# A change to a kernel

A Trainium2 kernel in Tile. Each change is traced through the code before it is run; then its result is given, and at the end why.

## The inputs

From the reference program:

~~~python
D_MODEL = 1024
BATCH = 1
SEQ = 512
DEPTH = 2
N_MIXERS = 2
N_LAYERS_A = (DEPTH + 1) // 2
N_LAYERS_B = DEPTH // 2
MLA_HEADS = 8
QK_NOPE = 128
QK_ROPE = 64
V_DIM = 128
Q_LORA = 384
KV_LORA = 256
ROPE_THETA = 10000.0
SWA_HEADS = 16
SWA_KV_HEADS = 4
SWA_HEAD_DIM = 64
WINDOW = 128
D_FF = 4 * D_MODEL
BLOCK_Q = 128
EPS = 1e-6
DEPTH_2 = 1
HEAD_DIM = 64
HEADS_PER_GROUP = 4
DILATED_GROUPS = ((128, 1), (512, 4), (2048, 16))
N_GROUPS = len(DILATED_GROUPS)
N_ATTN_HEADS = N_GROUPS * HEADS_PER_GROUP
ATTN_WIDTH = N_ATTN_HEADS * HEAD_DIM
ATTN_OUT_WIDTH = HEADS_PER_GROUP * HEAD_DIM
ROT_DIM = HEAD_DIM // 4
ROPE_THETA_2 = 500000.0
BLOCK = 128
POOL_WINDOWS = (2, 4, 8, 16)
POOL_GROUP_WIDTH = 128
POOL_WIDTH = len(POOL_WINDOWS) * POOL_GROUP_WIDTH
N_BRANCHES = 2
IN_WIDTH = 3 * ATTN_WIDTH + POOL_WIDTH + N_BRANCHES * D_MODEL
D_FF_2 = 2816
RMS_EPS = 1e-6
_drawn_inputs = setup_inputs
def setup_inputs(seed=0):
    out = dict(first_inputs(seed))
    for name, value in second_inputs(seed + 1).items():
        if name != "x":
            out[name + "_2"] = value
    return out
def setup_inputs(seed=0):
    import zlib
    import numpy as np
    out = dict(_drawn_inputs(seed))
    spreads = {}
    factors = {'g_mix': 5.706,
     'mla_g_q': 8.0,
     'mla_g_kv': 8.0,
     'swa_b_qkv': 8.0,
     'swa_sinks': 15.22,
     'swa_b_o': 8.0,
     'ffn1_norm_2': 6.457,
     'mix_norm_2': 6.213,
     'pool_scale_2': 18.306,
     'ffn2_norm_2': 25.495,
     'final_norm_2': 7.423}
    for name, (base, spread) in spreads.items():
        noise = np.random.default_rng([zlib.crc32(name.encode()), seed]).standard_normal(out[name].shape)
        drawn = base * np.exp(spread * noise) if base else spread * noise
        out[name] = __import__('jax').numpy.asarray(drawn.astype(out[name].dtype))
    for name, factor in factors.items():
        out[name] = (out[name] * factor).astype(out[name].dtype)
    return out
~~~

## The kernel

This version passes the check below. Parts that the changes do not touch are left out, as marked.

~~~python
from contextlib import ExitStack
import numpy as np
import concourse.bass as bass
import concourse.tile as tile
from concourse import mybir
from concourse._compat import with_exitstack
F32 = mybir.dt.float32
F32R = mybir.dt.float32r
I32 = mybir.dt.int32
AF = mybir.ActivationFunctionType
ALU = mybir.AluOpType
PSUM = bass.MemoryType.PSUM
T = 512
D = 1024
ND = D // 128
NB = T // 128
EPS = 1e-6
FULL = slice(0, T)
HALVES = (slice(0, T // 2), slice(T // 2, T))
# ... lines 20 to 22 left out
MLA_SCALE = 192.0 ** -0.5
POOL_WINDOWS = (2, 4, 8, 16)
RESIDUES = (1, 4, 4)
FF1_GROUPS = (8, 8, 8, 4, 4)
FF2_GROUPS = (6, 6, 6, 4)
_COLS = [
    ("b_ada", 96), ("g_mix", 16), ("g_mlp", 16), ("g_q", 3), ("g_kv", 2),
# ... lines 30 to 32 left out
_AT = {}
# ... lines 34 to 39 left out
    return t if r == 1 else t.rearrange("p (l r) -> p l r", r=r)
def _strided(t, r):
    return t if r == 1 else t.rearrange("p (r l) -> p l r", r=r)
def _tokens(t, b, r):
    if r == 1:
        return t[:, b * 128:b * 128 + 128]
    return t.rearrange("p (l r) -> p r l", r=r)[:, b]
class _Kernel:
    def __init__(self, ctx, tc, a, out, probe=None):
        self.nc, self.tc, self.a, self.out = tc.nc, tc, a, out
        self.sb = ctx.enter_context(tc.tile_pool(name="sb", bufs=1))
# ... lines 51 to 57 stand in the diff
        self.gains = {}
        self.weight_low = tc.nc.gpsimd
        self.bg = []
        self.jobs = []
    def tile(self, tag, shape=(128, T), dtype=F32, bufs=None):
        self.n += 1
        return self.sb.tile(list(shape), dtype, name=f"{tag}_{self.n}", tag=tag, bufs=bufs or self.bufs.get(tag, 1))
    def const(self, name, shape, dtype=F32):
        return self.sb.tile(list(shape), dtype, name=name, tag=name, bufs=1)
    def psum(self, tag, shape=(128, T)):
        self.n += 1
        return self.ps.tile(list(shape), F32, name=f"{tag}_{self.n}", tag=tag, bufs=2)
    def col(self, name, i=0, n=1):
        lo = _AT[name][0] + i
        return self.cols[:, lo:lo + n]
    def high(self, h, v, scale=None):
        if scale is None:
            self.nc.scalar.copy(h, v)
        else:
            self.nc.scalar.activation(h, v, AF.Copy, scale=scale)
    def low(self, l, v, h):
        self.nc.vector.tensor_tensor(out=l, in0=v, in1=h.bitcast(F32), op=ALU.subtract)
    def split(self, h, l, v):
        self.high(h, v)
        self.low(l, v, h)
    def pair(self, tag, shape=(128, T)):
        return self.tile(tag, shape, F32R), self.tile(tag, shape, F32R)
    def fpair(self, i):
        return self.pair("HA" if i < 5 else "HB")
# ... lines 87 to 95 stand in the diff
        self.high(h, w)
        self.weight_low.tensor_tensor(out=l, in0=w, in1=h.bitcast(F32), op=ALU.subtract)
        return h, l
    def weight(self, src, k, c=128):
        return self.wsplit(self.load(src, k, c), (k, c))
    def mm(self, out, lhsT, rhs, start, stop):
        self.nc.tensor.matmul(out, lhsT, rhs, start=start, stop=stop, skip_group_check=True)
    def mm3(self, out, wpair, xpair, start, stop):
        (wh, wl), (xh, xl) = wpair, xpair
        self.mm(out, wh, xh, start, False)
        self.mm(out, wh, xl, False, False)
        self.mm(out, wl, xh, False, stop)
    def product(self, out, w, xs, sl=FULL):
        n = len(xs)
        for k, (xh, xl) in enumerate(xs):
            self.mm3(out[:, sl], (w[0][:, k], w[1][:, k]), (xh[:, sl], xl[:, sl]), k == 0, k == n - 1)
    def products(self, todo, xs, halves):
        ws = [(self.weight(*src), self.psum(tag)) for src, tag in todo]
        for sl in HALVES if halves else (FULL,):
            for w, ps in ws:
                self.product(ps, w, xs, sl)
        return [ps for _, ps in ws]
    def push(self, job, first=False):
        self.jobs.insert(0 if first else len(self.jobs), job)
        return job
    def feed(self, n):
        while n and self.jobs:
            if next(self.jobs[0], None) is None:
                self.jobs.pop(0)
            else:
                n -= 1
    def until(self, job):
        while job in self.jobs:
            self.feed(1)
    def product_job(self, src, xs, done, tag="mm"):
        w = self.weight(src, len(xs))
        ps = self.psum(tag)
        for k, x in enumerate(xs):
            self.mm3(ps, (w[0][:, k], w[1][:, k]), x, k == 0, k == len(xs) - 1)
# ... lines 135 to 137 left out
    def partial_job(self, src, xs, js, update, tag="mm"):
        n = len(xs)
        for j in js:
            h, l = self.weight(src[j], n, 1024 // n)
            for c in range(8 // n):
                ps = self.psum(tag)
                cs = slice(c * 128, c * 128 + 128)
# ... lines 145 to 149 left out
    def rsqrt(self, v, n):
        nc = self.nc
        y = self.tile("nr_y", (128, 8), bufs=2)[:, :n]
        t = self.tile("nr_t", (128, 8))[:, :n]
        nc.vector.tensor_scalar(out=t.bitcast(I32), in0=v.bitcast(I32), scalar1=1, scalar2=None, op0=ALU.logical_shift_right)
        nc.vector.tensor_scalar(out=y.bitcast(I32), in0=t.bitcast(I32), scalar1=-1, scalar2=0x5F3759DF, op0=ALU.mult, op1=ALU.add)
        for _ in range(3):
            nc.vector.scalar_tensor_tensor(out=t, in0=y, scalar=-0.5, in1=y, op0=ALU.mult, op1=ALU.mult)
            nc.vector.tensor_tensor(out=t, in0=t, in1=v, op=ALU.mult)
            self.newton = nc.vector.scalar_tensor_tensor(out=y, in0=t, scalar=1.5, in1=y, op0=ALU.add, op1=ALU.mult)
        return y
    def square_sum(self, xs, sl=FULL, scale=None, tag="t1"):
# ... lines 162 to 164 left out
        for i, x in enumerate(xs):
            q = s if i == 0 else self.tile("t0")[:, :w]
            nc.scalar.activation(q, x[:, sl], AF.Square, scale=1.0 if scale is None else scale[:, i:i + 1])
            if i:
                nc.vector.tensor_tensor(out=s, in0=s, in1=q, op=ALU.add)
        return s
    def columns(self, s):
        ps = self.psum("aux")
        nb = s.shape[1] // 128
        for b in range(nb):
            self.mm(ps[:, b:b + 1], s[:, b * 128:b * 128 + 128], self.ones, True, True)
        return ps[:, :nb]
    def rms(self, sums, n):
        w = sums.shape[1]
        v = self.tile("nr_v", (128, 8))[:, :w]
        self.nc.vector.tensor_scalar(out=v, in0=sums, scalar1=1.0 / n, scalar2=EPS, op0=ALU.mult, op1=ALU.add)
        return self.rsqrt(v, w)
    def norm(self, xs, n, sl=FULL):
        return self.rms(self.columns(self.square_sum(xs, sl)), n)
    def spread(self, r, nb, rows=128):
        ps = self.psum("aux")
        for b in range(nb):
            self.nc.tensor.transpose(ps[:rows, b * 128:(b + 1) * 128], r[:, b:b + 1].to_broadcast([128, rows]), self.ident)
        return ps[:rows, :nb * 128]
# ... lines 189 to 218 stand in the diff
        return self.mod[layer][:, j:j + 1]
    def modulated(self, i, layer, which, rsb, out, sl=FULL):
        nc = self.nc
        key = layer, which, i
        if key not in self.gains:
            g = self.tile("G", (128, 1), bufs=10)
            gname = "g_mix" if which == 1 else "g_mlp"
            nc.vector.scalar_tensor_tensor(
                out=g, in0=self.mods(layer, f"sc{which}", i), scalar=1.0, in1=self.col(gname, layer * 8 + i),
                op0=ALU.add, op1=ALU.mult,
            )
            self.gains[key] = g
        sh = self.mods(layer, f"sh{which}", i)
        t = self.tile("t2")[:, :sl.stop - sl.start]
# ... lines 233 to 235 left out
        nc.vector.scalar_tensor_tensor(out=l, in0=t, scalar=sh, in1=h.bitcast(F32), op0=ALU.add, op1=ALU.subtract)
    def gained(self, i, gain, out, sl=FULL):
        h, l, x = out[0][:, sl], out[1][:, sl], self.x[i][:, sl]
        self.high(h, x, scale=gain)
        self.nc.vector.scalar_tensor_tensor(out=l, in0=x, scalar=gain, in1=h.bitcast(F32), op0=ALU.mult, op1=ALU.subtract)
    def mod_norm(self, layer, which):
        hs = []
        def step(sl):
            if not hs:
                hs.extend(self.fpair(i) for i in range(ND))
            rsb = self.spread(self.norm(self.x, D, sl), 2)
            for i in range(ND):
                self.modulated(i, layer, which, rsb, hs[i], sl)
        return hs, step
    def setup(self):
# ... lines 251 to 253 left out
        self.cond = self.tile("cond", (128, D))
        nc.sync.dma_start(self.cond, a["c"].partition_broadcast(128))
# ... lines 256 to 266 left out
        self.ada_ws = []
        self.bg = [(0, j + i) for i in range(8) for j in (8, 0)]
        self.ada_ahead(2)
        self.ident = self.const("ident", (128, 128))
        nc.sync.dma_start(self.ident, a["ident"])
        self.pos = self.tile("M3", (128, T // 2), I32)
        for h, sl in enumerate(HALVES):
            nc.sync.dma_start(self.pos[h * 64:h * 64 + 64], a["positions"][sl].partition_broadcast(64))
        self.mask = self.const("mask", (128, T))
    def rope_tables(self):
        nc = self.nc
        g = nc.vector
        ang, k, t = (self.tile("M3", (128, T // 2)) for _ in range(3))
        g.tensor_copy(ang, self.pos)
        g.tensor_scalar(out=ang, in0=ang, scalar1=self.col("inv_freq"), scalar2=None, op0=ALU.mult)
        magic = 1.5 * 2.0 ** 23
        two_pi = 2.0 * np.pi
        c1 = 6.28125
        c2 = float(np.float32(np.round((two_pi - c1) * 2 ** 21) / 2 ** 21))
        c3 = float(np.float32(two_pi - c1 - c2))
        g.tensor_scalar(out=k, in0=ang, scalar1=1.0 / two_pi, scalar2=magic, op0=ALU.mult, op1=ALU.add)
        r = ang
        for c in (c1, c2, c3):
            g.tensor_scalar(out=t, in0=k, scalar1=magic, scalar2=-c, op0=ALU.subtract, op1=ALU.mult)
            g.tensor_tensor(out=r, in0=r, in1=t, op=ALU.add)
        pi = float(np.nextafter(np.float32(np.pi), np.float32(0)))
        def wrap(v, sign):
            g.tensor_scalar(out=t, in0=v, scalar1=sign * pi, scalar2=-sign * two_pi, op0=ALU.is_gt if sign > 0 else ALU.is_lt, op1=ALU.mult)
            g.tensor_tensor(out=v, in0=v, in1=t, op=ALU.add)
        wrap(r, 1)
        wrap(r, -1)
        q = k
        g.tensor_scalar(out=q, in0=r, scalar1=float(np.pi / 2), scalar2=None, op0=ALU.add)
        wrap(q, 1)
        for v in (r, q):
            g.tensor_scalar(out=v, in0=v, scalar1=pi, scalar2=-pi, op0=ALU.min, op1=ALU.max)
        self.cos, self.sin = self.tile("tab"), self.tile("tab")
        for out, v, scale in ((self.sin, r, self.col("sin_sign")[0:64]), (self.cos, q, 1.0)):
            for h, sl in enumerate(HALVES):
                rows = slice(h * 64, h * 64 + 64)
# ... lines 307 to 320 stand in the diff
            self.high(t[own], v[own])
            self.low(t[other], v[own], t[own])
        return t0, t1
    def heads(self, v, tag, r=1):
        h, l = self.pair(tag)
        s = _natural(v, r)
        self.high(_strided(h, r), s)
        self.low(_strided(l, r), s, _strided(h, r))
        return h, l
    def scores(self, out, q, k, e, qs, ks):
        rows = slice(e * 64, e * 64 + 64)
        (qh, ql), (kh, kl) = q, k
        self.mm(out, qh[rows, qs], kh[rows, ks], True, False)
        self.mm(out, qh[rows, qs], kl[rows, ks], False, False)
        self.mm(out, ql[rows, qs], kh[rows, ks], False, True)
    def mla(self):
        nc, a = self.nc, self.a
        r = self.norm(self.x, D)
# ... lines 339 to 361 stand in the diff
        self.bg += [(1, j) for j in range(48)]
        def squares(ps):
            s = self.tile("t1")
            for i, p in enumerate(ps):
                q = s if i == 0 else self.tile("t0")
                nc.scalar.activation(q, p, AF.Square)
# ... lines 368 to 394 stand in the diff
            self.split(h, l, ps)
            return h, l
        def gated(n, ps, sl):
            self.add(n, ps[:, sl], sl, self.mods(0, "gt1", n))
        o = []
        ws, qr, vs, parts = {}, {}, {}, {}
        def turned(p):
            w = self.weight(a["mla_uqr"][p], 3)
            ps = self.psum("mm")
            for k in range(3):
                self.mm3(ps, (w[0][:, k], w[1][:, k]), cq[k], k == 0, k == 2)
# ... lines 406 to 416 stand in the diff
                    ps = self.psum("mm", (128, 2, 256))
# ... lines 418 to 424 stand in the diff
                vs[p].append((vh[:, b % 2], vl[:, b % 2]))
                if b % 2:
                    self.split(vh, vl, ps)
# ... lines 428 to 436 stand in the diff
                self.mm3(ps, (h[:, k, cs], l[:, k, cs]), x, k == 0, k == len(xs) - 1)
# ... lines 438 to 491 stand in the diff
            self.mm(ps[:, :n], qn[0][:, qs], kn[0][:, :n], True, False)
            self.mm(ps[:, :n], qn[0][:, qs], kn[1][:, :n], False, False)
            self.mm(ps[:, :n], qn[1][:, qs], kn[0][:, :n], False, False)
            self.mm(ps[:, :n], qr[:, qs], krp[0][:, :n], False, False)
            self.mm(ps[:, :n], qr[:, qs], krp[1][:, :n], False, True)
            s, m = self.tile("t1"), nm[:, i:i + 1]
            nc.vector.tensor_tensor_reduce(
                out=s[:, :n], in0=ps[:, :n], in1=self.mask[:, 384 - i * 128:512], scale=scales[:, i:i + 1],
# ... lines 500 to 526 stand in the diff
        rb = self.tile("t2")
        nc.scalar.copy(rb, self.spread(rw, NB))
        ops = self.psum("acc")
        for j in range(NB):
            n = T - j * 128
            at = (0, 0, 0, 384)[j]
            ph, pl = parts[(0, 1, 2, 1)[j]]
            self.mm3(ops[:, j * 128:], v[j], (ph[:, at:at + n], pl[:, at:at + n]), j == 0, j == NB - 1)
        nc.vector.tensor_tensor(out=rb, in0=ops, in1=rb, op=ALU.mult)
        h, l = self.pair("M1")
        self.split(h, l, rb)
        return h, l
    def partial(self, src, xs, js, update):
        n = len(xs)
        for j in js:
            h, l = self.weight(src[j], n, 1024 // n)
            for c in range(8 // n):
                ps = self.psum("acc")
                cs = slice(c * 128, c * 128 + 128)
                self.product(ps, (h[:, :, cs], l[:, :, cs]), xs)
                update(j * (8 // n) + c, ps, FULL)
    def tail(self, src, xs, update, after):
        self.weight_low = self.nc.vector
        ws = []
        k = len(xs)
        for j in range(k):
            if j < 3:
                h, l = self.weight(src[j], k, 1024 // k)
                ws += [(h[:, :, c:c + 128], l[:, :, c:c + 128]) for c in range(0, 1024 // k, 128)]
            else:
                w = self.load(src[j], 4, 256)
                for c in range(2):
                    h, l = self.tile("ph", (128, 4, 128), F32R), self.tile("pl", (128, 4, 128), F32R)
                    self.split(h, l, w[:, :, c * 128:c * 128 + 128])
                    ws.append((h, l))
        for sl in HALVES:
            for n in range(ND):
                ps = self.psum("acc")
                self.product(ps, ws[n], xs, sl)
                update(n, ps, sl)
            after(sl)
    def add(self, n, y, sl, gate):
        x = self.x[n][:, sl]
        self.nc.vector.scalar_tensor_tensor(out=x, in0=y, scalar=gate, in1=x, op0=ALU.mult, op1=ALU.add)
    def mlp(self, layer, hs, after):
# ... lines 572 to 575 left out
            r = self.tile("t0")
# ... lines 577 to 580 left out
        def gated(n, ps, sl):
            self.add(n, ps[:, sl], sl, self.mods(layer, "gt2", n))
        k = 0
        for g, n in enumerate(FF1_GROUPS):
            src = [(a["ff1"][layer * 32 + k + j], ND) for j in range(n)]
            if g == 0:
                for ps in self.products(list(zip(src[:3], ("mm", "mm", "s"))), hs, True):
                    mid(ps)
                src = src[3:]
# ... lines 590 to 592 left out
            last = g == len(FF1_GROUPS) - 1
            xs, src = mids[k:k + n], a[f"ff2_{layer}_{g}"]
# ... lines 595 to 606 left out
    def swa(self, hs):
# ... lines 608 to 621 left out
        def gated(n, ps, sl):
# ... lines 623 to 625 left out
        for _ in self.value_job(hs, a["swa_v"], 1, None, rows[:, 0:256], "M4", v):
# ... lines 627 to 637 left out
        def scores(c, e):
            hd = c // 4 * 8 + e * 4 + c % 4
            bias = self.tile("tab", (128, 256))
            nc.sync.dma_start(bias, a["alibi"][hd])
            nm, rw = (self.tile(t, (128, NB), bufs=4) for t in ("nm", "rw"))
            ps_ = self.band_scores(qs[c], ks[c // 4], e, bias, 0.125, nsink[:, hd:hd + 1], (nm, rw), "M2" if e else "P")
            se = self.tile("se", (128, NB), bufs=2)
            nc.scalar.activation(se, nm, AF.Exp, bias=sink[:, hd:hd + 1])
            nc.vector.tensor_tensor(out=rw, in0=rw, in1=se, op=ALU.add)
            nc.vector.reciprocal(rw, rw)
            return ps_, rw
        o = []
        with self.tc.manual_schedule(engines={mybir.EngineType.PE}):
            job = query(1)
            head = scores(0, 0)
            self.feed(2)
            for n in range(16):
                c, e = n // 2, n % 2
                p, rw = head
                pts = self.band_turned(p)
                self.feed(1)
                if n < 15:
                    if e:
                        self.until(job)
                        if c < 6:
                            job = query(c + 2)
                    head = scores(c + e, 1 - e)
                ops = self.band_values(pts, v, c // 4 * 2 + e)
                if e == 0:
                    of = self.tile("rb")
                r = self.tile("t2")[0:64]
# ... lines 669 to 677 left out
        hs, after = self.mod_norm(1, 2)
        self.tail(a["swa_o"][6:8], o[6:], gated, after)
        return hs
    def value_job(self, hs, src, res, rs, bias, tag, v, ptag="mm"):
        nc = self.nc
        ws = [self.weight(src[i], 4, 256) for i in range(2)]
        ps = [self.psum(ptag, (128, 2, 256)) for _ in range(2)]
# ... lines 685 to 702 left out
    def band_scores(self, q, k, e, bias, scale, first, stats, tag, width=256):
        nc = self.nc
        nm, rw = stats
        tiles = [
            (self.psum("s", (128, 2, width)), self.tile(tag, (128, 2, width)), self.tile("t1", (128, 2, width))) for _ in range(2)
        ]
        for i in (0, 2, 1, 3):
# ... lines 710 to 712 left out
            lo = max((i + 1) * 128 - width, 0)
# ... lines 714 to 717 left out
            with self.tc.high_priority(20):
# ... lines 719 to 722 left out
                nc.scalar.activation(
                    p[:, i % 2, width - n:], s[:, i % 2, width - n:], AF.Exp, scale=-1.0, bias=nm[:, i:i + 1],
                    accum_out=rw[:, i:i + 1],
                )
        return [tiles[i // 2][1][:, i % 2] for i in range(NB)]
    def weighted(self, out, v, j, kv, p, start, stop):
        cs = slice(kv * 64, kv * 64 + 64)
# ... lines 730 to 732 left out
    def band_turned(self, ps_):
        nc = self.nc
        pts = []
        for jj in range(2):
            pt = self.psum("aux", (128, 2, 256))
# ... lines 738 to 757 left out
    def block_turned(self, ps_):
        pt = self.psum("aux", (128, NB, 128))
# ... lines 760 to 769 left out
    def ffn_first(self):
# ... lines 771 to 774 left out
        hs, rb = [], []
        def step(sl):
            if not hs:
                hs.extend(self.fpair(i) for i in range(ND))
                rb.append(self.tile("rb"))
# ... lines 780 to 795 left out
    def gained_norm(self, gname, columns=None):
        hs, rb = [], []
        def step(sl):
            if not hs:
                hs.extend(self.fpair(i) for i in range(ND))
                rb.append(self.tile("rb"))
# ... lines 802 to 808 left out
    def ffn(self, hs, rb, which, after):
        nc, a = self.nc, self.a
        self.weight_low = nc.vector
        rb = rb[0]
# ... lines 813 to 816 left out
        for g, n in enumerate(FF2_GROUPS):
            for j in range(k, k + n):
                src = [(a[f"{which}_w1"][j], ND), (a[f"{which}_w3"][j], ND)]
# ... lines 820 to 826 left out
                t, u = self.tile("t0"), self.tile("t1")
# ... lines 828 to 833 left out
            last = g == len(FF2_GROUPS) - 1
            xs, src = mids[k:k + n], a[f"{which}_w2_{g}"]
# ... lines 836 to 844 left out
    def mix_norm(self):
        nc = self.nc
        r = self.const("r_mix", (128, 8))
        hs, rb, norm = self.gained_norm("mix_norm", r)
# ... lines 849 to 856 left out
    def mixer(self, hs, r, rb):
        nc, a = self.nc, self.a
        rb = rb[0]
        self.weight_low = nc.vector
        first = self.products([((a[f"mix_{n}"][c], ND), t) for n, c, t in (("k", 0, "mm"), ("k", 1, "mm"), ("q", 0, "s"))], hs, True)
        cos, sin = self.tile("tab"), self.tile("tab")
        for t, src in ((cos, a["cos2"]), (sin, a["sin2"])):
# ... lines 864 to 870 left out
        ks, vs, qs, jobs = {}, {g: [] for g in range(3)}, {}, {}
        tags = ("M1", "M2", "M1")
        stats = [[self.tile(f"st{g}{w}", (128, NB, 4)) for w in "ml"] for g in range(3)]
        def turned(ps, tag, g):
            t = self.tile("t0")
            self.rotate(t, ps, cos, sin)
            return self.heads(t, tag, RESIDUES[g])
# ... lines 878 to 881 left out
        def values(g, ptag="mm"):
            at = 0 if RESIDUES[g] == 1 else 4
            job = self.value_job(hs, a["mix_v"][2 * g:2 * g + 2], RESIDUES[g], lambda b: r[:, at + b:at + b + 1], None, tags[g], vs[g], ptag)
            jobs["v", g] = self.push(job)
# ... lines 886 to 892 left out
        def scores(n):
            g, c, e = n // 4, n // 2 % 2, n % 2
            need("k", g, c)
            need("q", g, c)
            st = [s[:, :, 2 * c + e] for s in stats[g]]
            bias = masks[:, 0:256] if g == 0 else masks[:, 128 + 128 * g:256 + 128 * g]
            return self.band_scores(qs[g, c], ks[g, c], e, bias, 0.125, 3e38, st, "P", 128 if g else 256)
# ... lines 900 to 905 left out
        with self.tc.manual_schedule(engines={mybir.EngineType.PE}):
# ... lines 907 to 921 left out
            head = scores(0)
            self.feed(2)
            for n in range(12):
                g, c, e = n // 4, n // 2 % 2, n % 2
                pts = self.block_turned(head) if g else self.band_turned(head)
                self.feed(2)
                if n < 11:
                    head = scores(n + 1)
                need("v", g)
                ops = self.block_values(pts, vs[g], 2 * c + e) if g else self.band_values(pts, vs[g], 2 * c + e)
                if e == 0:
                    og.append(self.tile("M3"))
# ... lines 934 to 970 left out
        hs, rb, after = self.gained_norm("ffn2_norm")
        self.tail(a["mix_out"][4:8], merged[4:], plain, after)
        return hs, rb
    def combine(self, og, stats):
        nc = self.nc
        sel = self.tile("tv", (4, 2, 128), F32R)
        t = self.tile("t0", (4, 2, 128))
# ... lines 978 to 980 left out
        for g, res in enumerate(RESIDUES):
            self.feed(1)
            pair = []
# ... lines 984 to 987 left out
                w = self.tile("M1")[0:4]
# ... lines 989 to 991 left out
        mn, z = self.tile("M1")[0:4], self.tile("M1")[0:4]
# ... lines 993 to 1003 left out
        parts = []
# ... lines 1005 to 1026 left out
    def pools(self, hs, rb, out, last):
        nc, a = self.nc, self.a
        parts = {}
        def means(g, ps):
            win = POOL_WINDOWS[g]
            p = self.tile("t0")
            nc.vector.tensor_tensor(out=p, in0=ps, in1=rb, op=ALU.mult)
            cur, step = p, 1
            while step < win:
                nxt = self.tile(f"t{1 + (step.bit_length() - 1) % 2}")
# ... lines 1037 to 1045 left out
            parts[g] = self.tile("ph", (128, T), F32R), self.tile("pl", (128, T), F32R)
# ... lines 1047 to 1060 left out
        ps = self.psum("mm")
# ... lines 1062 to 1068 left out
            y = self.tile("M1", (128, 2, T // 2))
# ... lines 1070 to 1074 left out
    def run(self):
# ... lines 1076 to 1078 left out
        hs1, after = self.mod_norm(1, 1)
# ... lines 1080 to 1083 left out
        hs1, rb, after = self.ffn_first()
        self.mlp(1, hs, after)
        hs, r, rb2, after = self.mix_norm()
# ... lines 1087 to 1094 left out
def _pack(w, c):
    k, n = w.shape
    return np.ascontiguousarray(w.reshape(k // 128, 128, n // c, c).transpose(2, 1, 0, 3))
def _quarters(w):
    return np.concatenate([_pack(w[:512], 256), _pack(w[512:], 256)])
def _halves(w):
    return np.ascontiguousarray(w.reshape(2, 4, 128, 256).transpose(0, 2, 1, 3))
def _lay(x, c, positions, w_ada, b_ada, g_mix, g_mlp, mla_w_dq, mla_g_q, mla_w_uq, mla_w_dkv,
         mla_g_kv, mla_w_ukv, mla_w_o, swa_w_qkv, swa_b_qkv, swa_sinks, swa_w_o, swa_b_o, w_ff1,
# ... lines 1104 to 1108 left out
    a["xT"] = np.ascontiguousarray(x[0].T.reshape(ND, 128, T))
    a["positions"] = np.ascontiguousarray(positions.reshape(T))
    a["c"] = np.ascontiguousarray(c[0])
    a["w_ada"] = np.ascontiguousarray(w_ada.transpose(0, 2, 1)).reshape(96, 128, D)
    inv_freq = (10000.0 ** (-np.arange(32) / 32.0)).astype(f)
    heads = np.arange(16).reshape(2, 2, 4).transpose(0, 2, 1).reshape(16)
    vec = {
        "b_ada": b_ada, "g_mix": g_mix, "g_mlp": g_mlp, "g_q": mla_g_q,
        "g_kv": mla_g_kv, "b_q": swa_b_qkv[0, :1024].reshape(16, 64)[heads], "b_k": swa_b_qkv[0, 1024:1280], "b_o": swa_b_o, "g_final": g_final,
        "ffn1_norm": ffn1_norm_2, "mix_norm": mix_norm_2, "ffn2_norm": ffn2_norm_2, "final_norm": final_norm_2,
        "pool_scale": pool_scale_2, "inv_freq": np.tile(inv_freq, 4),
        "sin_sign": np.tile(np.repeat(np.array([-1, 1], f), 32), 2),
    }
    a["cols"] = np.ascontiguousarray(np.concatenate([vec[n].reshape(w, 128) for n, w in _COLS]).T)
    a["rows"] = np.concatenate([swa_b_qkv[0, 1280:1536], swa_sinks[0]])
    dkv = mla_w_dkv[0]
    w = np.concatenate([mla_w_dq[0], dkv, dkv[:, 256:]], axis=1)
    a["mla_in"] = np.ascontiguousarray(w.reshape(ND, 128, 1, 768))
    uq = mla_w_uq[0].reshape(384, 4, 2, 192)
    a["mla_uqn"] = _pack(uq[..., :128].reshape(384, 1024), 256)
# ... lines 1129 to 1135 stand in the diff
    a["swa_v"] = _halves(qkv[:, 1280:])
    w = swa_w_o[0].reshape(16, 64, D)[heads]
    a["swa_o"] = np.concatenate([_pack(p, 512) for p in w.reshape(4, 256, D)])
    a["ff1"] = np.concatenate([_pack(w_ff1[l], 128) for l in range(2)])
    for l in range(2):
        k = 0
        for g, m in enumerate(FF1_GROUPS):
            a[f"ff2_{l}_{g}"] = _pack(w_ff2[l, k * 128:(k + m) * 128], 256 if m == 4 else 128)
            k += m
    for n, w1, w3, w2 in (("ffn1", ffn1_w1_2, ffn1_w3_2, ffn1_w2_2), ("ffn2", ffn2_w1_2, ffn2_w3_2, ffn2_w2_2)):
        a[f"{n}_w1"] = _pack(w1[0], 128)
        a[f"{n}_w3"] = _pack(w3[0], 128)
        k = 0
        for g, m in enumerate(FF2_GROUPS):
            a[f"{n}_w2_{g}"] = _pack(w2[0, k * 128:(k + m) * 128], 256 if m == 4 else 128)
            k += m
    win = w_in_2[0]
    turn = np.concatenate([np.arange(0, 8), np.arange(16, 40), np.arange(8, 16), np.arange(40, 64)])
    q, k = (win[:, o:o + 768].reshape(D, 12, 64)[:, :, turn].reshape(D, 768) for o in (0, 768))
    a["mix_q"], a["mix_k"] = _pack(q, 128), _pack(k, 128)
    a["mix_v"] = np.concatenate([_halves(win[:, o:o + 256]) for o in range(1536, 2304, 256)])
    a["pool_in"] = _pack(win[:, 2304:2816], 128)
    gates = win[:, 2816:].reshape(D, 2, 8, 128).transpose(0, 2, 1, 3)
    a["gates"] = _pack(gates.reshape(D, 2048), 128)
    a["branches"] = np.concatenate([_pack(w_branch_attn_2[0], 128), _pack(w_branch_pool_2[0], 128)], axis=2)
    a["pool_w"] = np.ascontiguousarray(pool_w_2[0].reshape(4, 128, 1, 128))
    a["mix_out"] = _quarters(w_out_2[0])
    a["ident"] = np.eye(128, dtype=f)
    i, j = np.arange(128)[:, None], np.arange(128)[None]
    tri = np.where(j <= i, 0.0, -BIG).astype(f)
    a["mask_mla"] = np.concatenate([np.zeros((128, 384), f), tri], axis=1)
# ... lines 1167 to 1171 left out
    same = (i % 4 == j % 4) & (j <= i)
    a["mask_mix"] = np.concatenate([np.where(m, 0.0, -BIG) for m in (keep, j <= i, same)], axis=1).astype(f)
    inv = (500000.0 ** (-np.arange(0, 16, 2) / 16.0)).astype(f)
    ang = (np.arange(T, dtype=f)[None] * inv[:, None]).astype(f)
    cos, sin = np.ones((2, 64, T), f), np.zeros((2, 64, T), f)
# ... lines 1177 to 1199 left out
~~~

## The check

Each version is built for the chip and then run in the instruction-level simulator with its race detector on. The run must end, and the outputs must be finite and agree with the reference within bounds. A version can fail by a data race, a semaphore race, a deadlock, NaN or inf, wrong values, a read of memory that it has not written, or a refusal by the build. The simulator fills memory that was never written with NaN and refuses most reads of bytes that still belong to an earlier tile. Tile gives a tile its slot at its first write; tiles of one tag take their slots in the order in which the code first writes them, while other ready work may be reordered; a deadlock over slots is found when the kernel is built.

## Change 1, to the kernel above

~~~diff
--- before.py
+++ after.py
@@ -51,7 +51,7 @@
         self.ps = ctx.enter_context(tc.tile_pool(name="ps", bufs=1, space=PSUM))
         self.probe = probe or (lambda name, tiles: None)
         self.bufs = {
-            "x": 8, "HA": 10, "HB": 6, "M1": 8, "M2": 8, "M3": 6, "M4": 6, "raw": 3, "ada": 2, "wh": 3, "wl": 3,
+            "x": 8, "HA": 10, "HB": 6, "M1": 8, "M2": 8, "M3": 6, "M4": 6, "raw": 4, "ada": 2, "wh": 3, "wl": 3,
             "t0": 2, "t1": 2, "t2": 2, "P": 3, "ph": 3, "pl": 3, "qs": 4, "tab": 2, "rb": 2,
         }
         self.n = 0
@@ -87,9 +87,9 @@
     def mpair(self, i):
         return self.pair(("M1", "M1", "M1", "M1", "M2", "M2", "M2", "M2", "M3", "M3", "M3", "M4", "M4", "M4")[i % 14])
     def load(self, src, k, c):
-        w = self.tile("raw", (128, 1024))[:, :k * c].rearrange("p (k c) -> p k c", c=c)
-        self.nc.sync.dma_start(w, src)
-        return w
+        w = self.tile("raw", (128, 1024))[:, :k * c]
+        self.nc.sync.dma_start(w if len(src.shape) == 2 else w.rearrange("p (k c) -> p k c", c=c), src)
+        return w.rearrange("p (k c) -> p k c", c=c)
     def wsplit(self, w, shape):
         k, c = shape
         h, l = (self.tile(tag, (128, 1024), F32R)[:, :k * c].rearrange("p (k c) -> p k c", c=c) for tag in ("wh", "wl"))
@@ -189,30 +189,38 @@
     def ada_load(self, layer, j, tags=None):
         src = self.a["w_ada"][layer * 48 + j]
         if tags is None:
-            w = self.tile("ada", (128, D))
+            w = self.tile("raw", (128, D))
             self.nc.sync.dma_start(w, src)
             return layer, j, [w]
         ws = [self.tile(tag) for tag in tags]
         for k, w in enumerate(ws):
             self.nc.sync.dma_start(w, src[:, k * T:k * T + T])
         return layer, j, ws
-    def ada_sum(self, layer, j, ws):
+    def ada_sum(self, layer, j, ws, shared=0):
+        nc = self.nc
         m = self.mod[layer][:, j:j + 1]
-        start = self.col("b_ada", layer * 48 + j)
+        b = self.col("b_ada", layer * 48 + j)
+        start = b
         at = 0
-        for w in ws:
+        for w in ws[:len(ws) - shared]:
             n = w.shape[1]
-            self.nc.vector.tensor_tensor_reduce(
+            nc.vector.tensor_tensor_reduce(
                 out=w, in0=w, in1=self.cond[:, at:at + n], scale=1.0, scalar=start, op0=ALU.mult, op1=ALU.add, accum_out=m
             )
             start = m
             at += n
+        if shared:
+            w = ws[-1]
+            part = self.tile("part", (128, 1), bufs=4)
+            nc.gpsimd.tensor_tensor(out=w, in0=w, in1=self.cond[:, at:], op=ALU.mult)
+            nc.scalar.activation(w, w, AF.Copy, accum_out=part)
+            nc.vector.tensor_tensor(out=m, in0=start, in1=part, op=ALU.add)
     def ada_ahead(self, n):
         for _ in range(n):
             self.ada_ws.append(self.ada_load(*self.bg.pop(0), ("M1", "M1") if len(self.bg) % 2 else ("M2", "M2")))
-    def step_ada(self, n=1):
+    def step_ada(self, n=1, shared=0):
         for _ in range(min(n, len(self.bg))):
-            self.ada_sum(*self.ada_load(*self.bg.pop(0)))
+            self.ada_sum(*self.ada_load(*self.bg.pop(0)), shared)
     def mods(self, layer, what, i):
         j = i + 8 * ("sh1", "sc1", "gt1", "sh2", "sc2", "gt2").index(what)
         assert (layer, j) not in self.bg
@@ -307,14 +315,15 @@
                 for lo in (0, 64):
                     to = slice(lo, lo + 64)
                     nc.scalar.activation(out[to, sl], v[rows], AF.Sin, scale=scale)
-    def rotate(self, out, v, cos, sin):
-        nc = self.nc
+    def rotate(self, out, v, cos, sin, engine=None):
+        nc = self.nc
+        engine = engine or nc.vector
         sw = self.tile("t1")
         for lo, hi in ((0, 32), (32, 0), (64, 96), (96, 64)):
             nc.scalar.copy(sw[lo:lo + 32], v[hi:hi + 32])
-        nc.vector.tensor_tensor(out=out, in0=v, in1=cos, op=ALU.mult)
-        nc.vector.tensor_tensor(out=sw, in0=sw, in1=sin, op=ALU.mult)
-        nc.vector.tensor_tensor(out=out, in0=out, in1=sw, op=ALU.add)
+        engine.tensor_tensor(out=out, in0=v, in1=cos, op=ALU.mult)
+        engine.tensor_tensor(out=sw, in0=sw, in1=sin, op=ALU.mult)
+        engine.tensor_tensor(out=out, in0=out, in1=sw, op=ALU.add)
     def stacked(self, v):
         t0, t1 = self.pair("qs")
         for t, own, other in ((t0, slice(0, 64), slice(64, 128)), (t1, slice(64, 128), slice(0, 64))):
@@ -339,23 +348,25 @@
         rsb = self.tile("P")
         nc.scalar.copy(rsb, self.spread(r, NB))
         outs = [self.psum(t) for t in ("mm", "mm", "s", "s", "acc", "acc")]
-        for w in self.ada_ws[:2]:
-            self.ada_sum(*w)
         newton = self.newton
+        self.ada_sum(*self.ada_ws[0])
+        with self.tc.issue_after(newton.ins):
+            self.ada_sum(*self.ada_ws[1])
         for i in range(ND):
             wh, wl = self.weight(a["mla_in"][i], 1, 768)
-            if i == 1:
-                self.rope_tables()
             if i < ND - 1:
                 self.ada_ahead(2)
                 with self.tc.issue_after(newton.ins):
-                    for w in self.ada_ws[-2:]:
-                        self.ada_sum(*w)
+                    for e, w in enumerate(self.ada_ws[-2:]):
+                        self.ada_sum(*w, e)
             xp = self.fpair(i)
             self.modulated(i, 0, 1, rsb, xp)
+            if i == 6:
+                with self.tc.issue_after(newton.ins):
+                    self.rope_tables()
             for n in range(6):
                 s = slice(n * 128, n * 128 + 128)
-                self.mm3(outs[n], (wh[:, 0, s], wl[:, 0, s]), xp, i == 0, i == ND - 1)
+                product = self.mm3(outs[n], (wh[:, 0, s], wl[:, 0, s]), xp, i == 0, i == ND - 1)
         nc.sync.dma_start(self.mask, a["mask_mla"])
         self.weight_low = nc.vector
         self.bg = [(0, 16 + i) for i in range(8)] + [(0, j + i) for i in range(8) for j in (32, 24)] + [(0, 40 + i) for i in range(8)]
@@ -368,27 +379,30 @@
                 if i:
                     nc.vector.tensor_tensor(out=s, in0=s, in1=q, op=ALU.add)
             return self.rms(self.columns(s), 128 * len(ps))
-        kv_rb = self.tile("rb")
-        nc.scalar.copy(kv_rb, self.spread(squares(outs[3:5]), NB))
         cq = []
         for i, p in enumerate(outs[0:3]):
             h, l = self.pair("HA")
             g = self.col("g_q", i)
             self.high(h, p, scale=g)
-            nc.vector.scalar_tensor_tensor(out=l, in0=p, scalar=g, in1=h.bitcast(F32), op0=ALU.mult, op1=ALU.subtract)
+            last = nc.vector.scalar_tensor_tensor(out=l, in0=p, scalar=g, in1=h.bitcast(F32), op0=ALU.mult, op1=ALU.subtract)
             cq.append((h, l))
         q_rs = self.const("q_rs", (128, NB))
-        nc.vector.tensor_scalar(out=q_rs, in0=squares(outs[0:3]), scalar1=-MLA_SCALE, scalar2=None, op0=ALU.mult)
-        ckv = []
-        for i, p in enumerate(outs[3:5]):
-            t = self.tile("t0")
-            nc.vector.scalar_tensor_tensor(out=t, in0=p, scalar=self.col("g_kv", i), in1=kv_rb, op0=ALU.mult, op1=ALU.mult)
-            ckv.append(self.pair("HA"))
-            self.split(*ckv[-1], t)
-        kr = self.tile("t0")
-        self.rotate(kr, outs[5], self.cos, self.sin)
+        kr = self.tile("t2")
+        nc.scalar.copy(kr, outs[5])
+        self.rotate(kr, kr, self.cos, self.sin, nc.gpsimd)
         krp = self.pair("M3")
         self.split(*krp, kr)
+        ckv = []
+        def latents(last):
+            kv_rb = self.tile("rb")
+            with self.tc.issue_after(last.ins):
+                s = squares(outs[3:5])
+            nc.scalar.copy(kv_rb, self.spread(s, NB))
+            for i, p in enumerate(outs[3:5]):
+                t = self.tile("t0")
+                nc.vector.scalar_tensor_tensor(out=t, in0=p, scalar=self.col("g_kv", i), in1=kv_rb, op0=ALU.mult, op1=ALU.mult)
+                ckv.append(self.pair("HA"))
+                self.split(*ckv[-1], t)
         self.probe("cq", [cq[i][0] for i in range(3)])
         def split(ps, tag):
             h, l = self.pair(tag)
@@ -406,11 +420,10 @@
                 if k == 2:
                     t = self.tile("t0")
                     nc.scalar.copy(t, ps)
-                    self.rotate(t, t, self.cos, self.sin)
+                    self.rotate(t, t, self.cos, self.sin, nc.gpsimd)
                     qr[p] = self.stacked(t)
                 yield True
         def values(p):
-            ws[p] = [None, self.weight(a["mla_ukv"][p], 2, 512)]
             vs[p] = []
             for b in range(NB):
                 if b % 2 == 0:
@@ -418,7 +431,7 @@
                     vh, vl = self.pair("M4" if p % 2 else "M3", (128, 2, 256))
                 tok = slice(b * 128, b * 128 + 128)
                 for k, (ch, cl) in enumerate(ckv):
-                    wh, wl = (w[:, k, 256:512] for w in ws[p][1])
+                    wh, wl = (w[:, k, 256:512] for w in ws[p, 1])
                     self.mm(ps[:, b % 2], ch[:, tok], wh, k == 0, False)
                     self.mm(ps[:, b % 2], ch[:, tok], wl, False, False)
                     self.mm(ps[:, b % 2], cl[:, tok], wh, False, k == 1)
@@ -428,9 +441,9 @@
                 yield True
         def part(n, i, xs):
             p, e = n // 2, n % 2
-            if ws[p][i] is None:
-                ws[p][i] = self.weight(a["mla_uqn"][p], 3, 256)
-            h, l = ws[p][i]
+            if e == 0:
+                ws[p, i] = self.weight(a["mla_ukv"][p], 2, 512) if i else self.weight(a["mla_uqn"][p], 3, 256)
+            h, l = ws[p, i]
             cs = slice(e * 128, e * 128 + 128)
             ps = self.psum("mm")
             for k, x in enumerate(xs):
@@ -438,54 +451,66 @@
                 if k == len(xs) - 1:
                     parts[n, i] = split(ps, "HB")
                 yield True
-        def scores(n, fill):
-            return self.mla_scores(parts.pop((n, 0)), qr[n // 2][n % 2], parts.pop((n, 1)), krp, q_rs, n % 2, fill)
-        def front(p):
-            self.push(turned(p))
-            self.push(values(p))
-        def all_of(job):
-            for _ in job:
-                pass
+        def scores(n):
+            return self.mla_scores(parts.pop((n, 0)), qr[n // 2][n % 2], parts.pop((n, 1)), krp, q_rs, n % 2, heads)
+        def keys_and_queries(n, i):
+            if n < 8:
+                for _ in part(n, i, (cq, ckv)[i]):
+                    pass
+        heads, pts = [], []
         with self.tc.manual_schedule(engines={mybir.EngineType.PE}):
-            front(0)
+            self.push(turned(0))
+            self.feed(3)
+            keys_and_queries(0, 0)
+            latents(last)
+            keys_and_queries(1, 0)
+            self.push(turned(1))
+            self.feed(3)
+            with self.tc.issue_after(self.newton.ins):
+                s = squares(outs[0:3])
+                nc.vector.tensor_scalar(out=q_rs, in0=s, scalar1=-MLA_SCALE, scalar2=None, op0=ALU.mult)
+            keys_and_queries(0, 1)
+            self.push(values(0))
             self.feed(4)
-            all_of(part(0, 0, cq))
-            all_of(part(0, 1, ckv))
-            self.feed(1)
-            head = scores(0, 1)
-            self.feed(9)
+            for _ in scores(0):
+                self.feed(1)
+            keys_and_queries(1, 1)
             for n in range(8):
                 p, e = n // 2, n % 2
-                self.step_ada(3)
-                fills = (0, 1, 1, 2) if n < 2 else (1, 2, 2, 7 - e) if n < 6 else (1, 1, 2, 4)
-                def keys_and_queries(i):
-                    if n < 7:
-                        all_of(part(n + 1, i, (cq, ckv)[i]))
-                pts = self.mla_turned(head[0], "M2" if e else None, keys_and_queries)
+                self.step_ada(3, 1)
+                nxt = scores(n + 1) if n < 7 else iter(())
+                turn = self.mla_turned(heads[n][0], "M2" if e else None, pts)
+                next(nxt, None)
+                next(nxt, None)
+                next(turn)
+                if e == 0 and 0 < p < 3:
+                    self.push(turned(p + 1))
+                next(nxt, None)
+                next(turn)
+                keys_and_queries(n + 2, 0)
+                next(nxt, None)
+                next(turn)
+                keys_and_queries(n + 2, 1)
                 if e == 0 and p < 3:
-                    front(p + 1)
-                if e == 0 and p:
+                    self.push(values(p + 1))
+                if e and p in (1, 2):
                     self.push(self.partial_job(a["mla_o"][2 * p - 2:2 * p], o[2 * p - 2:2 * p], range(2), gated, "acc"))
-                self.feed(fills[0])
+                if e == 0 or p == 0:
+                    self.feed(2)
                 cs = slice(e * 128, e * 128 + 128)
-                o.append(self.mla_values(pts, head[1], [(vh[:, cs], vl[:, cs]) for vh, vl in vs[p]]))
-                if n < 7:
-                    self.feed(fills[1])
-                    head = scores(n + 1, fills[2])
-                    self.feed(fills[3])
-            self.feed(1000)
+                o.append(self.mla_values(pts[n], heads[n][1], [(vh[:, cs], vl[:, cs]) for vh, vl in vs[p]]))
+                self.feed(1000)
         hs, after = self.mod_norm(0, 2)
-        self.tail(a["mla_o"][6:8], o[-2:], gated, after)
+        self.tail(a["mla_o"][4:8], o[-4:], gated, after)
         return hs
-    def mla_scores(self, qn, qr, kn, krp, scales, e, fill):
+    def mla_scores(self, qn, qr, kn, krp, scales, e, out):
         nc = self.nc
         nm = self.tile("nm", (128, NB), bufs=4)
         rw = self.tile("rw", (128, NB), bufs=4)
         t = [self.tile(tag) for tag in (("M2", "M2", "M4") if e else ("P", "P", "P"))]
         ps_ = [t[0][:, :128], t[1], t[0][:, 128:], t[2]]
+        out.append((ps_, rw))
         for i in range(NB):
-            if i == 2:
-                self.feed(fill)
             n = (i + 1) * 128
             qs = slice(i * 128, i * 128 + 128)
             ps = self.psum("s")
@@ -500,27 +525,28 @@
                 scalar=3e38, op0=ALU.add, op1=ALU.min, accum_out=m,
             )
             nc.scalar.activation(ps_[i][:, :n], s[:, :n], AF.Exp, scale=-1.0, bias=m, accum_out=rw[:, i:i + 1])
-        return ps_, rw
-    def mla_turned(self, ps_, parts_tag, between):
+            yield
+    def mla_turned(self, ps_, parts_tag, out):
         nc = self.nc
         parts = [
             (self.tile(parts_tag or "ph", (128, n), F32R), self.tile(parts_tag or "pl", (128, n), F32R))
             for n in (512, 512, 256)
         ]
-        for i, p in enumerate(ps_):
-            if i == 3:
-                between(0)
+        out.append(parts)
+        for blocks, to in (
+            (((0, 0), (1, 0), (1, 1)), ((0, 0, 256), (1, 0, 128))),
+            (((2, 0), (2, 1), (2, 2)), ((0, 256, 128), (1, 128, 128), (2, 0, 128))),
+            (((3, 0), (3, 1), (3, 3), (3, 2)), ((0, 384, 128), (1, 256, 256), (2, 128, 128))),
+        ):
             pt = self.psum("aux", (128, 4, 128))
-            order = (0, 1, 3, 2) if i == 3 else range(i + 1)
-            for at, j in enumerate(order):
-                nc.tensor.transpose(pt[:, at], p[:, j * 128:(j + 1) * 128], self.ident)
+            for at, (i, j) in enumerate(blocks):
+                nc.tensor.transpose(pt[:, at], ps_[i][:, j * 128:(j + 1) * 128], self.ident)
             pt = pt.rearrange("p a b -> p (a b)")
-            lo = (0, 128, 384, 512) if i == 3 else (0, 128, 256, 384)
-            for m in range(min(i + 1, 3)):
-                to = slice((i - m) * 128, (i - m) * 128 + lo[m + 1] - lo[m])
-                self.split(parts[m][0][:, to], parts[m][1][:, to], pt[:, lo[m]:lo[m + 1]])
-        between(1)
-        return parts
+            lo = 0
+            for m, at, n in to:
+                self.split(parts[m][0][:, at:at + n], parts[m][1][:, at:at + n], pt[:, lo:lo + n])
+                lo += n
+            yield
     def mla_values(self, parts, rw, v):
         nc = self.nc
         nc.vector.reciprocal(rw, rw)
@@ -1129,7 +1155,9 @@
     a["mla_uqr"] = _pack(uq[..., 128:].reshape(384, 512), 128)
     ukv = mla_w_ukv[0].reshape(256, 4, 2, 2, 128).transpose(0, 1, 3, 2, 4)
     a["mla_ukv"] = _pack(ukv.reshape(256, 2048), 512)
-    a["mla_o"] = np.concatenate([_pack(w, 512) for w in mla_w_o[0].reshape(4, 256, D)])
+    w = mla_w_o[0]
+    a["mla_o"] = [_pack(w[:256], 512), _pack(w[256:512], 512), _pack(w[512:], 256)]
+    a["mla_o"] = np.concatenate([p.reshape(-1, 128, 1024) for p in a["mla_o"]])
     qkv = swa_w_qkv[0]
     a["swa_q"] = _pack(qkv[:, :1024].reshape(D, 16, 64)[:, heads].reshape(D, 1024), 128)
     a["swa_k"] = _pack(qkv[:, 1024:1280], 128)
~~~

### Trace

1. Hunks in order.
- bufs: "raw" goes 3 to 4; "ada" is no longer allocated in the printed code.
- `load`: a 2-D source is copied flat, and the view is rearranged after.
- `ada_load` uses "raw". `ada_sum` gains a GpSimd multiply, an ACT accumulate and tag "part"; `step_ada` passes `shared`.
- `rotate`: the engine becomes a parameter.
- `mla` input loop: `issue_after` edges; `rope_tables` moves to i == 6.
- Latents: `squares(outs[3:5])` moves into `latents`, and `squares(outs[0:3])` into the manual schedule. kr moves to tag "t2" on GpSimd.
- `turned`, `values`, `part`: GpSimd rotate; `ws` is keyed by (p, i).
- Main loop: `scores` and `mla_turned` become generators. The tail takes four o pairs.
- `mla_turned`: blocks are packed into three aux tiles.
- `mla_o` is laid out as (8,128,1024).

2. "raw" and "ada". The two ada slots shrink from 4 KiB to 2 KiB, for the gates that still use the tag, and one raw slot of 4 KiB comes, so space stays about the same. "part" is four small tiles. No space question remains.

3. `load` and `mla_o`. `_pack(w[:256],512)` is (2,128,2,512), and the last part is (4,128,4,256). Flattened, they give 2+2+4 = 8 rows of [128,1024]. `partial_job` on rows 0:2 and 2:4 reads k=2, c=512; the tail on rows 4:8 reads k=4, c=256. Both match the packing.

4. `ada_sum` with shared=1 and one raw tile: `ws[:0]` is empty, at=0, start=b. GpSimd multiplies w by `cond[:, 0:]`, both SBUF; ACT sums into part; DVE writes m = b + part. With two M1/M2 tiles, the first half puts its sum in m and the second adds part. Both values are whole sums, and every byte read has a writer.

5. GpSimd and PSUM. The Trainium skill's PSUM page bars GpSimd from PSUM. For kr, `nc.scalar.copy(kr, outs[5])` comes first; in `turned`, `nc.scalar.copy(t, ps)` does. All three GpSimd operations then see SBUF only. In place is sound: the four sw copies read v before the multiply overwrites it, and Tile orders that pair.

6. Moved reads of PSUM. `outs` takes tags mm, mm, s, s, acc, acc, each tag with two slots. So outs[0] and outs[1] hold both "mm" slots. Who reads them last? In the old code `squares(outs[0:3])` stood before any further "mm" tile. Now it is traced after this sequence: `self.push(turned(0)); self.feed(3)`, `keys_and_queries(0, 0)`, `latents(last)`, `keys_and_queries(1, 0)`, `turned(1)`, `feed(3)`.

7. Count "mm" tiles. outs[0] is the first, outs[1] the second, and `ps = self.psum("mm")` in turned(0) the third. The third needs a slot of outs[0] or outs[1]. A tile's release depends on all its accessors, including `nc.scalar.activation(q, p, AF.Square)` from the later `squares(outs[0:3])`. So in outs[0]'s slot turned(0)'s first matmul must wait for at least Square(outs[0]).

8. Can that Square run early? It is an ACT instruction. `issue_after(self.newton.ins)` adds edges only to instructions on newton's engine, DVE, so the edge itself does not hold the Square. ACT is not listed in `manual_schedule(engines={mybir.EngineType.PE})`, so hoisting is not forbidden by that line either. The destination must be checked next.

9. For i == 0, `q = s` with `s = self.tile("t1")`; for i == 1, q is a "t0" tile. Tiles of one tag get their first write in code order. Which "t1" tiles precede this s? kr's rotate takes one sw. `feed(3)` on turned(0) runs k = 0, 1, 2, and at k == 2 it calls `self.rotate(t, t, self.cos, self.sin, nc.gpsimd)`, whose `sw = self.tile("t1")` comes next. Then come the s of `squares(outs[3:5])`, the sw of turned(1), and only then the s of `squares(outs[0:3])`.

10. Follow the chain. Square(outs[0]) writes the s that is behind turned(0)'s sw in "t1". That sw is first written by `nc.scalar.copy(sw[lo:lo + 32], v[hi:hi + 32])`, where v is t, copied from turned(0)'s ps. That ps is filled by PE matmuls waiting for an "mm" slot, and outs[0]'s slot waits for Square(outs[0]). The cycle is closed. Might outs[1]'s slot serve instead? Square(outs[1]) writes a "t0" q, and turned(0)'s t is an earlier "t0" tile that also waits on ps. That way is closed too.

11. Does PE order offer an escape? PE is kept in code order, and the `columns` matmuls of `latents` come after turned(0), so newton of `latents` cannot arrive first. No engine can break the cycle.

12. Remaining places. `values(p)` reads `ws[p, 1]`: `part(2p, 1)` sets it at e == 0 before each push, and `keys_and_queries(0, 1)` precedes `values(0)`. `scores(n+1)` pops parts made one trip before: n=0 pops (1,0) and (1,1), n=3 pops (4,·) made at n=2, and n=7 takes `iter(())`. qr[2] is pushed at n=2 and drained by `feed(1000)`.

13. Packed transposes. The first aux tile holds (0,0), (1,0), (1,1): 256 columns to part 0 at 0 and 128 to part 1 at 0. The third holds (3,0), (3,1), (3,3), (3,2): 128 to part 0 at 384, 256 to part 1 at 256, 128 to part 2 at 128. Part 1 thus holds (1,1), (2,1), (3,1), (3,3), as `mla_values` reads with at = 384 for j = 3. Values agree.

14. M1 and HB. o[4] needs o[0]'s slots; the partial job pushed at n=3 is drained there. o[6] likewise follows n=5. Before scores(0), HB holds (0,0), (1,0), (0,1), three pairs in six slots. (1,1) comes after scores(0). No second cycle shows here.

15. Weighing. Indices, operands and values close. The moved `squares(outs[0:3])` leaves both "mm" slots held by reads whose outputs stand behind turned(0)'s own "t1" and "t0" tiles. This holds on any schedule that keeps tag order, and the build would meet it first. The forecast is a deadlock over slots, found when the kernel is built.

Verdict before the run: it deadlocks (chance of passing: 13 in 100).

### Result

The version deadlocked.

~~~text
DeadlockException: Deadlock detected!
Tile mm_144_590 (needed by I-591, InstMatmult from kernel.py::102) is waiting for a slot of tag 'mm' of pool 'ps' (bufs=2); all of that tag's slots are held by mm_29_152, mm_30_153.
Tile wh_188_757 (needed by I-759, InstTensorCopy from kernel.py::75) is waiting for a slot of tag 'wh' of pool 'sb' (bufs=3); all of that tag's slots are held by wh_142_586, wh_150_618, wh_173_696.
Tile tab_1204_5844 (needed by I-5845, InstDMACopy from kernel.py::667) is waiting for a slot of tag 'tab' of pool 'sb' (bufs=2); all of that tag's slots are held by tab_122_494, tab_123_495.
Tile raw_339_1308 (needed by I-1309, InstDMACopy from kernel.py::91) is waiting for a slot of tag 'raw' of pool 'sb' (bufs=4); all of that tag's slots are held by raw_187_755, raw_240_932, raw_249_972, raw_330_1268.
If the tiles on a line above must be live at the same time, raise bufs= for their tag or give some of them another tag.
  line 1223, in kernel: with tile.TileContext(nc) as tc:
~~~

## Trying a fix

Steps 7 to 10 found it: mm_144_590 is the "mm" tile of `turned(0)`, and mm_29_152 and mm_30_153 are `outs[0]` and `outs[1]`, awaiting late squares. Only the sums must precede `turned(0)`; the column products and Newton steps may stay where the change put them.

~~~diff
--- before.py
+++ after.py
@@ -379,5 +379,5 @@
                 if i:
                     nc.vector.tensor_tensor(out=s, in0=s, in1=q, op=ALU.add)
-            return self.rms(self.columns(s), 128 * len(ps))
+            return s
         cq = []
         for i, p in enumerate(outs[0:3]):
@@ -388,4 +388,5 @@
             cq.append((h, l))
         q_rs = self.const("q_rs", (128, NB))
+        q_sum = squares(outs[0:3])
         kr = self.tile("t2")
         nc.scalar.copy(kr, outs[5])
@@ -397,5 +398,5 @@
             kv_rb = self.tile("rb")
             with self.tc.issue_after(last.ins):
-                s = squares(outs[3:5])
+                s = self.rms(self.columns(squares(outs[3:5])), 256)
             nc.scalar.copy(kv_rb, self.spread(s, NB))
             for i, p in enumerate(outs[3:5]):
@@ -468,5 +469,5 @@
             self.feed(3)
             with self.tc.issue_after(self.newton.ins):
-                s = squares(outs[0:3])
+                s = self.rms(self.columns(q_sum), 384)
                 nc.vector.tensor_scalar(out=q_rs, in0=s, scalar1=-MLA_SCALE, scalar2=None, op0=ALU.mult)
             keys_and_queries(0, 1)
~~~

The squares of `outs[0:3]` now stand ahead of the "t1" and "t0" tiles of `turned(0)`, so both "mm" slots come free without PE. `q_sum` holds one of two "t1" slots past `turned(1)`; the swap tiles and the sum in `latents` pass through the other, each freed by work earlier in PE order. The 256 and 384 match the old `128 * len(ps)`. The main risk is a second fault later in the reordered loop, which this deadlock hid. Chance of passing: 80 in 100.

The patched version passed the check.

The run confirms that the build now orders every tile and that the outputs agree; it does not prove any hunk alone, and the patched version was not run on a chip. The patch cures the fault for the check. It gives up the `issue_after` edge on the adds of `q_sum`, and one "t1" slot stays held until `self.columns(q_sum)`. The column products and Newton steps stay late, as the change wanted.

## Why change 1 failed

The deciding rule is stated with the check: tiles of one tag are first written in code order. Moving the whole of `squares(outs[0:3])` moved the first writes of its "t1" and "t0" tiles behind those of `turned(0)`. The message shows the "mm" holders; the other links come from the code. Before the change, the same Squares stood ahead of `front(0)`, so nothing of `turned(0)` came before them in those tags.

The "wh", "raw" and "tab" lines are likely consequences.

On a chip. The build stops while the instructions are being ordered, so no program exists and nothing reaches a chip.

The trace in hindsight. The forecast was right. Steps 6 to 10 decided it. The message settles that `outs[0]` and `outs[1]` held both slots; it does not print the "t1" and "t0" links, which rest on the code and the tag-order rule. The deciding steps use printed lines. The failing version was never simulated, so its message says nothing of the values in steps 3, 4 and 13; the patched version keeps those lines and passes. The trace named no second fault, and the run showed none.

To carry over. When a tile's last read is moved past the first write of a later tile of its tag, count that tag's slots, then check whether the moved read itself waits on the work that needs the slot. It can wait through its data, through an engine kept in code order, or, as here, because its destination shares a tag with an earlier tile that is written only after that work.
